# A change to a kernel

A Trainium2 kernel in raw Bass. Each change is traced through the code before it is run; then its result is given, and at the end why.

## The inputs

From the reference program:

~~~python
D_MODEL = 1024
BATCH = 1
SEQ = 256
DEPTH = 2
GRID_W = 64
NA_HEADS = 16
NA_HEAD_DIM = D_MODEL // NA_HEADS
WIN_H = 8
WIN_W = 16
GQA_Q_HEADS = 16
GQA_KV_HEADS = 4
GQA_HEAD_DIM = D_MODEL // GQA_Q_HEADS
ROPE_THETA = 10000.0
Q_BLOCK = 128
D_FF = D_MODEL * 7 // 2
N_EXPERTS = 8
TOP_K = 2
EPS = 1e-6
N_EVEN = (DEPTH + 1) // 2
N_ODD = DEPTH // 2
kernel_name = "hybrid_natten_axial_gqa_moe_encoder"
_drawn_inputs = setup_inputs
def setup_inputs(seed: int = 0) -> dict:
    key = jax.random.key(seed)
    ks = jax.random.split(key, 16)
    f32 = jnp.float32
    D = D_MODEL
    nq = GQA_Q_HEADS * GQA_HEAD_DIM
    nkv = GQA_KV_HEADS * GQA_HEAD_DIM
    def w(k, shape, fan_in):
        return jax.random.normal(k, shape, f32) * (fan_in ** -0.5)
    return {
        "x": jax.random.normal(ks[0], (BATCH, SEQ, D), f32),
        "norm_g": 1.0 + 0.05 * jax.random.normal(ks[1], (DEPTH, 4, D), f32),
        "na_w_qkv": w(ks[2], (N_EVEN, D, 3 * NA_HEADS * NA_HEAD_DIM), D),
        "na_rpb": 0.02 * jax.random.normal(ks[3], (N_EVEN, NA_HEADS, 2 * WIN_H - 1, 2 * WIN_W - 1), f32),
        "na_w_o": w(ks[4], (N_EVEN, NA_HEADS * NA_HEAD_DIM, D), NA_HEADS * NA_HEAD_DIM),
        "gqa_w_qkv": w(ks[5], (N_ODD, D, nq + 2 * nkv), D),
        "gqa_q_norm": 1.0 + 0.05 * jax.random.normal(ks[6], (N_ODD, GQA_HEAD_DIM), f32),
        "gqa_k_norm": 1.0 + 0.05 * jax.random.normal(ks[7], (N_ODD, GQA_HEAD_DIM), f32),
        "gqa_w_o": w(ks[8], (N_ODD, nq, D), nq),
        "ffn_w_gate": w(ks[9], (N_EVEN, D, D_FF), D),
        "ffn_w_up": w(ks[10], (N_EVEN, D, D_FF), D),
        "ffn_w_down": w(ks[11], (N_EVEN, D_FF, D), D_FF),
        "moe_w_router": w(ks[12], (N_ODD, D, N_EXPERTS), D),
        "moe_w_gate": w(ks[13], (N_ODD, N_EXPERTS, D, D_FF), D),
        "moe_w_up": w(ks[14], (N_ODD, N_EXPERTS, D, D_FF), D),
        "moe_w_down": w(ks[15], (N_ODD, N_EXPERTS, D_FF, D), D_FF),
    }
def setup_inputs(seed=0):
    import zlib
    import numpy as np
    out = dict(_drawn_inputs(seed))
    spreads = {}
    factors = {}
    for name, (base, spread) in spreads.items():
        noise = np.random.default_rng([zlib.crc32(name.encode()), seed]).standard_normal(out[name].shape)
        drawn = base * np.exp(spread * noise) if base else spread * noise
        out[name] = __import__('jax').numpy.asarray(drawn.astype(out[name].dtype))
    for name, factor in factors.items():
        out[name] = (out[name] * factor).astype(out[name].dtype)
    return out
~~~

## The kernel

This version passes the check below. Parts that the changes do not touch are left out, as marked.

~~~python
from contextlib import ExitStack
import numpy as np
import concourse.bass as bass
from concourse import mybir
F32 = mybir.dt.float32
F32R = mybir.dt.float32r
I32 = mybir.dt.int32
ACT = mybir.ActivationFunctionType
ALU = mybir.AluOpType
AX = mybir.AxisListType
P = 128
D = 1024
SEQ = 256
T = SEQ // P
KC = D // P
# ... lines 16 to 22 left out
D_FF = D * 7 // 2
E = 8
# ... lines 25 to 29 left out
NORM_HEADS = HEADS + KV_HEADS
MASKED = -1e30
COLS = 512
# ... lines 33 to 39 stand in the diff
O0 = Q0 + 2 * (3 * D // COLS)
F0 = O0 + 2 * (D // COLS)
Q1 = F0 + FFN_PIECES
O1 = Q1 + 2 * (QKV1 // COLS)
J0 = O1 + 2 * (D // COLS)
JOB_COLS = E + 1
C_IDENT, C_BEFORE, C_ONES, C_IOTA = 0, P, 2 * P, 3 * P
C_TRI = C_IOTA + SEQ
C_COS = C_TRI + E * E
C_SIN = C_COS + T * HD
C_ALL = C_SIN + T * HD
def constants():
# ... lines 52 to 56 left out
    c[:, C_TRI:C_TRI + E * E] = np.tril(np.ones((E, E)), -1).reshape(1, -1)
# ... lines 58 to 71 left out
def encoder_kernel(nc, x, norm_g, na_w_qkv, na_rpb, na_w_o, gqa_w_qkv, gqa_q_norm, gqa_k_norm, gqa_w_o,
# ... lines 73 to 75 left out
    with ctx:
        def sb(name, shape, dt=F32, scope=None):
            return (scope or ctx).enter_context(nc.sbuf_tensor(name, shape, dt))
# ... lines 79 to 84 left out
        nrm = sb("nrm", [P, T, D])
        act_hi = sb("act_hi", [P, KC, SEQ], F32R)
        act_lo = sb("act_lo", [P, KC, SEQ], F32R)
        gain = sb("gain", [P, 2, D])
        cst = sb("cst", [P, C_ALL])
        wr = sb("wr", [P, KC, E])
# ... lines 91 to 94 left out
        part, meansq, std, rstd = (small[:, 4 * i:4 * i + 2] for i in range(4))
# ... lines 96 to 120 left out
        layer1.close()
        attn.close()
        ffn = ExitStack()
        hid = sb("hid", [P, T, COLS], F32, ffn)
        sil = sb("sil", [P, T, COLS], F32, ffn)
        hT_hi = sb("hT_hi", [P, 2, T, PK * P], F32R, ffn)
        hT_lo = sb("hT_lo", [P, 2, T, PK * P], F32R, ffn)
        tok_hi = sb("tok_hi", [P, T, D], F32R, ffn)
        tok_lo = sb("tok_lo", [P, T, D], F32R, ffn)
        y_sb = sb("y_sb", [P, D], F32, ffn)
        routing = ExitStack()
        fT = sb("fT", [P, KC, SEQ], F32, routing)
        routing.close()
        second = ExitStack()
# ... lines 135 to 140 stand in the diff
        pick_gT = sb("pick_gT", [P, T, P], F32, ffn)
        logit = sb("logit", [P, T, E], F32, ffn)
        pair = sb("pair", [P, T, E, E], F32, ffn)
        pair2 = sb("pair2", [P, T, E, E], F32, ffn)
        chosen = sb("chosen", [P, T, E], F32, ffn)
        gate = sb("gate", [P, T, E], F32, ffn)
        pos = sb("pos", [P, T, E], F32, ffn)
        r8 = sb("r8", [P, 6, E], F32, ffn)
        r1 = sb("r1", [P, 16], F32, ffn)
        prod8 = sb("prod8", [P, T, E], F32, ffn)
# ... lines 151 to 153 left out
        wide = sb("wide", [P, E], I32, ffn)
        ffn.close()
        ps = ctx.enter_context(nc.psum_tensor("ps", [P, 8, COLS], F32))
        landed = [sem(f"piece_landed_{i}") for i in range(RAW)]
        hi_ready, lo_ready, piece_used = sem("hi_ready"), sem("lo_ready"), sem("piece_used")
        x_in, cst_in, gain_in = [sem("x_in_0"), sem("x_in_1")], sem("cst_in"), [sem("gain_in_0"), sem("gain_in_1")]
        bias_in, bias_masked, qk_gain_in, wr_in = sem("bias_in"), sem("bias_masked"), sem("qk_gain_in"), sem("wr_in")
        ident_in, gain_used = sem("ident_in"), sem("gain_used")
        sumsq_ready, meansq_ready, std_ready = sem("sumsq_ready"), sem("meansq_ready"), sem("std_ready")
        nrm_ready, nrm_turned, act_hi_ready, act_ready = (
            sem("nrm_ready"), sem("nrm_turned"), sem("act_hi_ready"), sem("act_ready"))
        h_ready, tile0_done, scaled_ready = sem("h_ready"), sem("tile0_done"), sem("scaled_ready")
# ... lines 166 to 175 left out
        tok_hi_ready, tok_ready, fT_ready, logits_ready = (
            sem("tok_hi_ready"), sem("tok_ready"), sem("fT_ready"), sem("logits_ready"))
        logits_kept, logits_exp, chosen_ready, pos_ready, wide_ready = (
            sem("logits_kept"), sem("logits_exp"), sem("chosen_ready"), sem("pos_ready"), sem("wide_ready"))
        cur_ready, pick_ready, gathered, x_hi_ready, x_ready = (
            sem("cur_ready"), sem("pick_ready"), sem("gathered"), sem("x_hi_ready"), sem("x_ready"))
        pick_turned, pickT_ready, y_kept, scattered, y_added = (
            sem("pick_turned"), sem("pickT_ready"), sem("y_kept"), sem("scattered"), sem("y_added"))
        pick2_ready, gathered2, x2_hi_ready, x2_ready, pick2_turned, pick2T_ready = (
            sem("pick2_ready"), sem("gathered2"), sem("x2_hi_ready"), sem("x2_ready"), sem("pick2_turned"),
# ... lines 186 to 225 left out
        PRODUCTS = {1: (O0, 0, F0), 3: (Q1 - 2, 4, Q1), 5: (O1, 0, J0)}
# ... lines 227 to 245 left out
        def _(sp):
            def load(n, src, job=0):
                if not isinstance(n, int) or n >= RAW or not isinstance(job, int):
                    sp.wait_ge(lo_ready, job * FFN_PIECES + n - RAW + 1)
# ... lines 250 to 260 left out
            for t in range(T):
                sp.wait_ge(h_ready, 4 * T - T + t + 1)
# ... lines 263 to 265 left out
        def _(pool):
            def load_gain(k):
# ... lines 268 to 270 left out
                pool.dma_start(gain[:, k % 2, :], g.to_broadcast([P, D])).then_inc(gain_in[k % 2], 16)
# ... lines 272 to 281 left out
            for a in range(2):
# ... lines 283 to 288 left out
                pool.wait_ge(bias_masked, 2 * a + 1)
                pool.affine_select(out=b[:, :, WIN_W:], in_=b[:, :, WIN_W:], compare_op=ALU.is_ge, fill=MASKED,
# ... lines 291 to 303 stand in the diff
            def split_until(end, job=None):
                for n in range(split_at[0], end):
                    base = 0 if job is None else job
                    act.wait_ge(landed[n % RAW], (base * (FFN_PIECES // RAW) + n // RAW + 1) * 16)
                    if n >= SPLIT:
                        act.wait_ge(piece_used, base * FFN_PIECES + n - SPLIT + 1)
                    act.activation(w_hi[:, n % SPLIT], raw[:, n % RAW], ACT.Copy).then_inc(hi_ready, 1)
                split_at[0] = end
# ... lines 312 to 317 left out
            def square_h(k, t):
# ... lines 319 to 321 left out
                else:
                    act.wait_ge(h_ready, T * (k // 2) - T + t + 1)
                act.activation(junk[:], h[:, t, :], ACT.Square, accum_out=sumsq[:, t, 0:1]).then_inc(sumsq_ready, 1)
            def square_product(k, t, j):
# ... lines 326 to 328 left out
                act.activation(junk[:, 0:COLS], ps[:, PRODUCTS[k][1] + 2 * t + j, :], ACT.Square,
                               accum_out=sumsq[:, t, j:j + 1]).then_inc(sumsq_ready, 1)
            def keep_turned(k, t):
                act.wait_ge(nrm_turned, T * (k // 2) + t + 1)
                bank = TURN_BANK[k] + 2 * t
                act.activation(act_hi[:, :, t * P:(t + 1) * P],
                               ps[:, bank:bank + 2, :].rearrange("p b (c n) -> p (b c) n", c=4), ACT.Copy
                               ).then_inc(act_hi_ready, 1)
            def norms(k):
                after = PRODUCTS[k][2]
                act.preload_act_table(ACT.Sqrt)
                if k == 3:
                    split_until(after + 1)
                square_product(k, 0, 0)
                if k != 3:
                    square_product(k, 1, 0)
                    split_until(after + 1)
                square_product(k, 0, 1)
                root(k, 0)
                square_h(k + 1, 0)
                root(k + 1, 0)
# ... lines 350 to 369 stand in the diff
                        act.activation(dst, src, ACT.Copy).then_inc(s["o_hi_ready"], 1)
                    if u < units:
# ... lines 372 to 380 left out
                    if 1 <= u <= units:
                        act.wait_ge(s["probs_turned"], u)
                        if u >= 3:
                            act.wait_ge(s["o_ready"], u - 2)
# ... lines 385 to 390 stand in the diff
                    last = first_piece(s) + 3
                    split_until(base + last + 3, job)
                    act.wait_ge(piece_used, pieces + (base + last + 1))
                    act.activation(sil[:], ps[:, 0:4:2, :], ACT.Silu).then_inc(s_of["silu"], 1)
                    if s > 0:
                        split_until(base + min(last + 4, FFN_PIECES), job)
                    act.wait_ge(s_of["turned"], steps + s + 1)
                    act.activation(hT_hi[:, s % 2], ps[:, 0:4:2, :], ACT.Copy).then_inc(s_of["hT_hi"], 1)
                split_until(base + FFN_PIECES, job)
# ... lines 400 to 403 left out
            for t in range(T):
                keep_turned(0, t)
                split_until(t + 1)
            for j in range(6):
                split_until(min(Q0 + 2 * j + 2 + 2, O0))
                act.wait_ge(piece_used, Q0 + 2 * j + 2)
                b = 4 * (j % 2)
                if j < 4:
# ... lines 412 to 416 left out
                    else:
                        act.activation(kT[:, chunks, :], ps[:, b:b + 4, 0:SEQ], ACT.Copy).then_inc(qkv_kept[0], 1)
# ... lines 419 to 429 left out
            def keep_heads(j):
# ... lines 431 to 433 left out
                act.activation(dst.rearrange("p c (t n) -> p c t n", t=T), src, ACT.Copy).then_inc(heads_kept, 1)
            for j in range(3):
                heads = KV_HEADS if j == 0 else 8
                split_until(min(Q1 + 2 * j + 4, O1))
                act.wait_ge(piece_used, Q1 + 2 * j + 2)
# ... lines 439 to 443 left out
                act.activation(qkv[:, :, c0:c0 + COLS], ps[:, 2 * j:2 * j + 2, :], ACT.Copy).then_inc(qkv_kept[1], 1)
# ... lines 445 to 449 left out
            keep_heads(2)
            attention(1, O1)
# ... lines 452 to 464 stand in the diff
            act.preload_act_table(ACT.Silu)
            def keep_gathered(j, bank=6):
                act.wait_ge(gathered, j + 1)
                act.activation(slots(act_hi, 0), gathered_in(bank), ACT.Copy).then_inc(x_hi_ready, 1)
            def start_job(j):
                split_at[0] = J0 + SPLIT if isinstance(j, int) else J0
# ... lines 471 to 477 stand in the diff
                start_job(j)
                act.sem_inc(pick2T_ready, 1)
                act.sem_inc(x2_hi_ready, 1)
                for s in range(STEPS):
                    split_until(J0 + 6 * s + (4 if s else 6), j)
                    act.wait_ge(piece_used, j * FFN_PIECES + (J0 + first_piece(s) + 4))
                    act.activation(sil[:, 0, :], ps[:, 2 * (s % 2), :], ACT.Silu).then_inc(fj["silu"], 1)
                    split_until(J0 + min(6 * s + 8, FFN_PIECES), j)
# ... lines 486 to 493 stand in the diff
                act.activation(pick_gT2[:], ps[:, 1, 0:T * P].rearrange("p (t n) -> p t n", t=T), ACT.Copy
                               ).then_inc(pick2T_ready, 1)
                act.wait_ge(gathered2, j + 1)
                act.activation(slots(act_hi, 1), gathered_in(6), ACT.Copy).then_inc(x2_hi_ready, 1)
                swiglu_both_tiles(J0, fj, j)
# ... lines 499 to 505 stand in the diff
            with act.Fori(1, E) as j:
                by_width(act, j, wide_job, narrow_job)
            act.preload_act_table(ACT.Sqrt)
            for t in range(T):
                free_junk(7, t, 0)
                act.wait_ge(y_added, E * T + t + 1)
                act.activation(junk[:], nrm[:, t, :], ACT.Square, accum_out=sumsq[:, t, 0:1]).then_inc(sumsq_ready, 1)
                root(7, t)
        @block.vector
        def _(dve):
            split_at = [0]
            links = [0]
            def link(ins):
                links[0] += 1
                ins.then_inc(dve_chain, 1)
                dve.wait_ge(dve_chain, links[0])
            def split_until(end, job=None):
                for n in range(split_at[0], end):
                    base = 0 if job is None else job
                    dve.wait_ge(hi_ready, base * FFN_PIECES + n + 1)
                    dve.tensor_tensor(w_lo[:, n % SPLIT], raw[:, n % RAW], w_hi[:, n % SPLIT].bitcast(F32),
                                      ALU.subtract).then_inc(lo_ready, 1)
                split_at[0] = end
# ... lines 529 to 539 left out
            def normalise(k, t):
                inverse(k, t)
                dve.scalar_tensor_tensor(nrm[:, t, :], h[:, t, :], rstd[:, t:t + 1], gain[:, 0, :],
                                         ALU.mult, ALU.mult).then_inc(nrm_ready, 1)
            def keep_turned(k, t):
# ... lines 545 to 547 left out
                dve.tensor_tensor(act_lo[:, :, tok], ps[:, bank:bank + 2, :].rearrange("p b (c n) -> p (b c) n", c=4),
                                  act_hi[:, :, tok].bitcast(F32), ALU.subtract).then_inc(act_ready, 1)
            def norms(k):
                n, bank, after = PRODUCTS[k]
                def scale(t, j):
                    dve.wait_ge(sumsq_ready, SUMS[k, t, j])
                    cols = slice(j * COLS, (j + 1) * COLS)
                    dve.tensor_tensor(nrm[:, t, cols], ps[:, bank + 2 * t + j, :], gain[:, 1, cols], ALU.mult
                                      ).then_inc(scaled_ready, 1)
                    if j == 0:
                        link(dve.tensor_scalar(part[:, t:t + 1], sumsq[:, t, 0:1], 1.0 / D, EPS, ALU.mult, ALU.add))
                def add(t, beside=lambda: None):
# ... lines 560 to 564 left out
                    dve.wait_ge(scaled_ready, 2 * T * (k // 2) + done)
                    dve.scalar_tensor_tensor(h[:, t, :], nrm[:, t, :], rstd[:, t:t + 1], h[:, t, :],
                                             ALU.mult, ALU.add).then_inc(h_ready, 1)
                    dve.wait_ge(h_ready, T * (k // 2) + t + 1)
                dve.wait_ge(gain_in[1], 16 * (k // 2 + 1))
                dve.wait_ge(gain_in[0], 16 * ((k + 1) // 2 + 1))
                if k == 3:
                    split_until(after + 1)
                scale(0, 0)
                if k != 3:
                    scale(1, 0)
                    split_until(after + 1)
                add(0)
                mean_square(k + 1, 0)
                normalise(k + 1, 0)
# ... lines 580 to 586 stand in the diff
                dve.sem_inc(gain_used, 2)
                split_until(after + SPLIT)
                if k != 5:
                    keep_turned(k + 1, 1)
            def attention(i, following):
# ... lines 592 to 598 stand in the diff
                        banks = ps[:, 2 * (u % 2):2 * (u % 2) + 2, :]
                        if i == 0:
                            if u >= 2:
                                dve.wait_ge(s["probs_turned"], u - 1)
                            for q in range(4):
                                par, b = q // 2, q % 2
                                link_max = dve.tensor_tensor_reduce(
                                    sc[:, u % 2, q, :], banks[:, par, b * SEQ:(b + 1) * SEQ],
                                    bias[:, 4 * a + par + 2 * b, 2 - 2 * t:6 - 2 * t, :].rearrange("p i n -> p (i n)"),
                                    1.0, -3e38, ALU.add, ALU.max, pmax[:, u % 2, q:q + 1])
                            link_max.then_inc(s["biased"], 1)
                            dve.wait_ge(s["biased"], u + 1)
                            dve.tensor_scalar(nmax[:, u % 2, :], pmax[:, u % 2, :], -1.0, None, ALU.mult
# ... lines 612 to 615 left out
                    if 1 <= u <= units:
                        half = (u - 1) % 2
                        dve.wait_ge(s["exp_ready"], u)
                        link(dve.reciprocal(rsums[:, half, :], psums[:, half, :]))
                        for q in range(4):
                            last = dve.tensor_scalar(sc[:, half, q, :], sc[:, half, q, :], rsums[:, half, q:q + 1],
                                                     None, ALU.mult)
                        last.then_inc(s["probs_ready"], 1)
                    if u >= 3:
                        dve.wait_ge(s["o_hi_ready"], u - 2)
# ... lines 626 to 631 stand in the diff
                for g, scale in enumerate((HD ** -0.5, 1.0)):
                    for t in range(T):
                        cos = cst[:, C_COS + t * HD:C_COS + (t + 1) * HD]
# ... lines 635 to 637 left out
                        link(dve.scalar_tensor_tensor(qk_cos[:, g, t, :], cos, scale, qk_gain[:, g, :],
                                                      ALU.mult, ALU.mult))
                        for b in range(2):
                            link(dve.scalar_tensor_tensor(swapped[:, :, b, :], sin[:, :, b, :], scale,
                                                          other[:, :, 1 - b, :], ALU.mult, ALU.mult))
            def rotate_heads(j):
# ... lines 644 to 650 left out
                link(dve.tensor_reduce(head_ss[:, j, :, 0:n], rb, AX.X, ALU.add))
                dve.tensor_scalar(head_ms[:, j, :, 0:n], head_ss[:, j, :, 0:n], 1.0 / HD, EPS, ALU.mult, ALU.add
# ... lines 653 to 674 left out
            def swiglu_both_tiles(base, s_of, job=None):
                steps = 0 if job is None else job * STEPS
                for s in range(STEPS):
# ... lines 678 to 680 left out
                    dve.tensor_tensor(hid[:], sil[:], ps[:, 1:4:2, :], ALU.mult).then_inc(s_of["hid"], 1)
# ... lines 682 to 694 left out
            dve.wait_ge(nrm_ready, T)
            dve.sem_inc(gain_used, 1)
            for t in range(T):
                keep_turned(0, t)
                split_until(t + 1)
            split_until(O0)
            dve.wait_ge(bias_masked, 4)
            attention(0, O0)
            split_until(F0)
# ... lines 704 to 707 left out
            for j in range(3):
                split_until(min(Q1 + 2 * j + 4, O1))
                rotate_heads(j)
# ... lines 711 to 716 stand in the diff
            tri = cst[:, C_TRI:C_TRI + E * E]
            lj = logit[:].unsqueeze(2).to_broadcast([P, T, E, E])
            le = logit[:].unsqueeze(3).to_broadcast([P, T, E, E])
            dve.tensor_tensor(pair[:], lj, le, ALU.is_gt)
            link(dve.tensor_tensor(pair2[:], lj, le, ALU.is_equal))
            link(dve.tensor_tensor(pair2[:].rearrange("p t e j -> p t (e j)"), pair2[:].rearrange("p t e j -> p t (e j)"),
                                   tri.unsqueeze(1).to_broadcast([P, T, E * E]), ALU.mult))
            link(dve.tensor_tensor(pair[:], pair[:], pair2[:], ALU.add))
            link(dve.tensor_reduce(prod8[:], pair[:], AX.X, ALU.add))
# ... lines 726 to 728 left out
            link(dve.tensor_tensor(gate[:], gate[:], chosen[:], ALU.mult))
            link(dve.tensor_reduce(r1[:, 2:2 + T], gate[:], AX.X, ALU.add))
            link(dve.reciprocal(r1[:, 4:4 + T], r1[:, 2:2 + T]))
            for t in range(T):
                link(dve.tensor_scalar(job_gate[:, t, 0:E], gate[:, t, :], r1[:, 4 + t:5 + t], None, ALU.mult))
            dve.wait_ge(pos_ready, 1)
            link(dve.scalar_tensor_tensor(pos[:], ps[:, 1, 0:T * E].rearrange("p (t e) -> p t e", t=T), 1.0,
                                          chosen[:], ALU.add, ALU.mult))
            dve.tensor_scalar(wide[:], ps[:, 1, T * E:(T + 1) * E], float(P), None, ALU.is_gt).then_inc(wide_ready, 1)
            dve.tensor_scalar(job_pos[:, :, 0:E], pos[:], -1.0, None, ALU.add)
            dve.memset(job_pos[:, :, E:JOB_COLS], -1.0)
            link(dve.memset(job_gate[:, :, E:JOB_COLS], 0.0))
            def one_hot(first_slot, ready):
                iota = cst[:, C_IOTA + first_slot:C_IOTA + first_slot + P]
# ... lines 743 to 748 stand in the diff
                if used is not None:
                    dve.wait_ge(used, j)
# ... lines 751 to 754 left out
                one_hot(0, pick_ready)
            def keep_gathered(j, bank=6):
                dve.wait_ge(x_hi_ready, j + 1)
# ... lines 758 to 765 stand in the diff
                first = isinstance(j, int)
                split_at[0] = J0 + SPLIT if first else J0
                split_until(J0 + SPLIT, j)
                if not first:
                    dve.wait_ge(y_added, T * j)
                    add_outputs(j - 1)
            def narrow_job(j):
                start_job(j)
                dve.sem_inc(pick2_ready, 4)
                dve.sem_inc(x2_ready, 1)
                for s in range(STEPS):
                    split_until(J0 + 6 * s + (4 if s else 6), j)
                    dve.wait_ge(fj["silu"], j * STEPS + s + 1)
                    dve.tensor_tensor(hid[:, 0, :], sil[:, 0, :], ps[:, 2 * (s % 2) + 1, :], ALU.mult
                                      ).then_inc(fj["hid"], 1)
                    if s == STEPS - 1:
                        build_pick(j + 1, pick_turned)
                    split_until(J0 + min(6 * s + 8, FFN_PIECES), j)
                    dve.wait_ge(fj["hT_hi"], j * STEPS + s + 1)
                    dve.tensor_tensor(hT_lo[:, 0, 0, :], ps[:, 2 * (s % 2), :], hT_hi[:, 0, 0, :].bitcast(F32),
                                      ALU.subtract).then_inc(fj["hT"], 1)
                keep_gathered(j + 1)
            def wide_job(j):
                start_job(j)
                dve.wait_ge(pick_turned, j + 1)
                one_hot(P, pick2_ready)
                dve.wait_ge(x2_hi_ready, j + 1)
                dve.tensor_tensor(slots(act_lo, 1), gathered_in(6), slots(act_hi.bitcast(F32), 1), ALU.subtract
                                  ).then_inc(x2_ready, 1)
# ... lines 795 to 804 stand in the diff
                dve.memset(nrm[:, t, :], 0.0).then_inc(y_added, 1)
            keep_gathered(0)
            by_width(dve, 0, wide_job, narrow_job)
            with dve.Fori(1, E) as j:
                by_width(dve, j, wide_job, narrow_job)
            dve.wait_ge(y_added, E * T)
# ... lines 811 to 821 stand in the diff
                wh, wl = w_hi[:, slot, b, :], w_lo[:, slot, b, :]
                pe.matmul(out, hi, wh, start=start, stop=False)
                pe.matmul(out, hi, wl, start=False, stop=False)
                return pe.matmul(out, lo, wh, start=False, stop=stop)
            def take(n, job=None):
                pe.wait_ge(lo_ready, (0 if job is None else job * FFN_PIECES) + n + 1)
            def turn_norm(k, t):
                if k == 0 and t == 0:
                    pe.wait_ge(ident_in, 16)
                pe.wait_ge(nrm_ready, T * (k // 2) + t + 1)
                for c in range(KC):
                    ins = pe.transpose(ps[:, TURN_BANK[k] + 2 * t + c // 4, (c % 4) * P:(c % 4 + 1) * P],
                                       nrm[:, t, c * P:(c + 1) * P], ident)
                ins.then_inc(nrm_turned, 1)
            def token_blocks(n, half, t, bank):
                for b in range(PK):
                    c = PK * half + b
                    tok = slice(t * P, (t + 1) * P)
                    last = product(ps[:, bank, :], act_hi[:, c, tok], act_lo[:, c, tok], n % SPLIT, b,
                                   c == 0, c == KC - 1)
                return last
            def two_pieces(n, banks, job=None):
                for half in range(2):
# ... lines 845 to 847 left out
                    last.then_inc(piece_used, 1)
            def two_pieces_turning(n, banks, k):
                turn_norm(k, 0)
                pe.wait_ge(act_ready, T * (k // 2) + 1)
                for t in range(T):
# ... lines 853 to 855 left out
                    for half in range(2):
# ... lines 857 to 859 left out
                        if t == 1:
                            last.then_inc(piece_used, 1)
            def output_product(n):
                two_pieces(n, lambda t: 2 * t)
                for t in range(T):
                    for half in range(2):
# ... lines 866 to 868 left out
                        if t == 1:
                            last.then_inc(piece_used, 1)
# ... lines 871 to 922 left out
            def swiglu_both_tiles(base, s_of, first_gate, first_up, job=None):
                steps = 0 if job is None else job * STEPS
                for s in range(STEPS):
# ... lines 926 to 933 left out
                    if s >= 1:
# ... lines 935 to 937 left out
                        last.then_inc(piece_used, 1)
# ... lines 939 to 943 left out
                    if s >= 1:
# ... lines 945 to 947 left out
                        last.then_inc(piece_used, 1)
# ... lines 949 to 951 left out
            for j in range(4):
                if j >= 2:
                    pe.wait_ge(qkv_kept[0], j - 1)
                for half in range(2):
# ... lines 956 to 966 left out
                    last.then_inc(piece_used, 1)
# ... lines 968 to 976 left out
            for t in range(T):
                for half in range(2):
# ... lines 979 to 982 left out
                    last.then_inc(tile0_done if t == 0 else piece_used, 1)
# ... lines 984 to 1005 left out
            attention(1, lambda head: head // 4,
                      lambda c, head: qkv[:, c, v_at + (head // 4) * HD:v_at + (head // 4 + 1) * HD],
# ... lines 1008 to 1018 stand in the diff
            last.then_inc(logits_ready, 1)
            pe.wait_ge(chosen_ready, 1)
            before, ones = cst[:, C_BEFORE:C_BEFORE + P], cst[:, C_ONES:C_ONES + P]
            pe.matmul(ps[:, 1, 0:E], before, chosen[:, 0, :], start=True, stop=True)
            pe.matmul(ps[:, 1, E:2 * E], ones, chosen[:, 0, :], start=True, stop=False)
            pe.matmul(ps[:, 1, E:2 * E], before, chosen[:, 1, :], start=False, stop=True)
            pe.matmul(ps[:, 1, 2 * E:3 * E], ones, chosen[:, 0, :], start=True, stop=False)
            pe.matmul(ps[:, 1, 2 * E:3 * E], ones, chosen[:, 1, :], start=False, stop=True).then_inc(pos_ready, 1)
            def gather_slots(banks, signal):
                for c in range(KC):
                    o = ps[:, banks[c // 4], (c % 4) * P:(c % 4 + 1) * P]
                    for t in range(T):
                        pe.matmul(o, tok_hi[:, t, c * P:(c + 1) * P], pick[:, t, :], start=(t == 0), stop=False)
                        last = pe.matmul(o, tok_lo[:, t, c * P:(c + 1) * P], pick[:, t, :], start=False,
# ... lines 1033 to 1041 stand in the diff
            def scatter(parts):
                for t, bank in enumerate((4, 2)):
                    for half in range(2):
                        for i, (to_token, y) in enumerate(parts):
# ... lines 1046 to 1052 stand in the diff
                pe.sem_inc(pick2_turned, 1)
                for s in range(STEPS):
                    n = J0 + first_piece(s)
                    q = 2 * (s % 2)
                    if s == 1:
                        pe.wait_ge(y_added, T * j + T)
                    for m in range(4):
# ... lines 1060 to 1062 left out
                        token_blocks(n + m, m % 2, 0, q + m // 2).then_inc(piece_used, 1)
                        if m == 1 and s >= 1:
                            turn_hidden(j, s - 1)
                    if s >= 1:
                        pe.wait_ge(fj["hT"], j * STEPS + s)
                        for half in range(2):
                            take(n + 4 + half, j)
                            down_blocks(n + 4 + half, s - 1, half, 0, 0, 4).then_inc(piece_used, 1)
                turn_hidden(j, STEPS - 1)
                gather(j + 1)
                pe.wait_ge(fj["hT"], j * STEPS + STEPS)
                for half in range(2):
# ... lines 1075 to 1092 stand in the diff
                        token_blocks(n + half, half, 1, 2).then_inc(piece_used, 1)
                pe.wait_ge(x_ready, j + 1)
                swiglu_both_tiles(J0, fj, first_gate, lambda: pe.wait_ge(pick2T_ready, j + 1), j)
                pe.wait_ge(fj["hT"], j * STEPS + STEPS)
                gather(j + 1, (1, 3))
                for half in range(2):
                    n = J0 + FFN_PIECES - 2 + half
                    take(n, j)
                    for t in range(T):
# ... lines 1102 to 1110 stand in the diff
                    last = pe.transpose(ps[:, 2 * (s % 2), b * P:(b + 1) * P], hid[:, 0, b * P:(b + 1) * P], ident)
# ... lines 1112 to 1118 stand in the diff
                by_width(pe, j, wide_job, narrow_job)
_INS = ["x", "norm_g", "na_w_qkv", "na_rpb", "na_w_o", "gqa_w_qkv", "gqa_q_norm", "gqa_k_norm", "gqa_w_o",
        "ffn_w_gate", "ffn_w_up", "ffn_w_down", "moe_w_router", "moe_w_gate", "moe_w_up", "moe_w_down"]
def kernel(**inputs):
# ... lines 1123 to 1132 left out
    args.append(nc.dram_tensor("out_0", (1, SEQ, D), F32, kind="ExternalOutput").ap())
# ... lines 1134 to 1136 left out
~~~

## The check

Each version is built for the chip and then run in the instruction-level simulator with its race detector on. The run must end, and the outputs must be finite and agree with the reference within bounds. A version can fail by a data race, a semaphore race, a deadlock, NaN or inf, wrong values, a read of memory that it has not written, or a refusal by the build. The simulator fills memory that was never written with NaN and refuses most reads of bytes that still belong to an earlier tile.

## Change 1, to the kernel above

~~~diff
--- before.py
+++ after.py
@@ -33,7 +33,6 @@
 PK = 4
 RAW = 6
 SPLIT = 3
-SPLIT_UNIT = 3
 STEPS = D_FF // COLS
 FFN_PIECES = 6 * STEPS
 Q0 = 0
@@ -135,6 +134,9 @@
         y_sb2 = sb("y_sb2", [P, D], F32, second)
         pick_gT2 = sb("pick_gT2", [P, T, P], F32, second)
         second.close()
+        last = ExitStack()
+        scaled_sum = sb("scaled_sum", [P, T, D], F32, last)
+        last.close()
         ffn.enter_context(nc.sbuf_tensor("under_fT", [P, KC, SEQ], F32))
         pick = sb("pick", [P, T, P], F32R, ffn)
         pick_g = sb("pick_g", [P, T, P], F32, ffn)
@@ -291,13 +293,13 @@
                                    base=WIN_W // 2 - 1 - WIN_W + GRID_W - 1, pattern=[[0, rows], [-1, edge]],
                                    channel_multiplier=-1).then_inc(bias_masked, 1)
             pool.dma_start(cst[:, P:], consts[:, P:]).then_inc(cst_in, 16)
+            pool.dma_start(wr[:], moe_w_router[0].rearrange("(b p) e -> p b e", p=P)).then_inc(wr_in, 16)
             for k in range(2, 5):
                 load_gain(k)
             for i, g in enumerate((gqa_q_norm, gqa_k_norm)):
                 pool.dma_start(qk_gain[:, i, :], g.to_broadcast([P, HD])).then_inc(qk_gain_in, 16)
             for k in range(5, 8):
                 load_gain(k)
-            pool.dma_start(wr[:], moe_w_router[0].rearrange("(b p) e -> p b e", p=P)).then_inc(wr_in, 16)
         @block.scalar
         def _(act):
             split_at = [0]
@@ -350,20 +352,31 @@
                 if k == 3:
                     square_product(k, 1, 0)
                 square_product(k, 1, 1)
-                if k != 5:
+                if k == 5:
+                    keep_fT(0)
+                else:
                     keep_turned(k + 1, 0)
                 root(k, 1)
-                split_until(after + 2)
+                if k != 5:
+                    split_until(after + 2)
                 square_h(k + 1, 1)
                 root(k + 1, 1)
+                if k == 5:
+                    keep_fT(1)
                 split_until(after + SPLIT)
                 if k != 5:
                     keep_turned(k + 1, 1)
+            def keep_fT(t):
+                act.wait_ge(nrm_turned, T * 3 + t + 1)
+                act.activation(fT[:, :, t * P:(t + 1) * P],
+                               ps[:, 4 + 2 * t:6 + 2 * t, :].rearrange("p b (c n) -> p (b c) n", c=4), ACT.Copy
+                               ).then_inc(fT_ready, 1)
+                act.wait_ge(nrm_ready, T * 3 + t + 1)
+                act.activation(tok_hi[:, t, :], nrm[:, t, :], ACT.Copy).then_inc(tok_hi_ready, 1)
             def attention(i, following):
                 s = att[i]
                 units = 2 * HEADS // 4
                 for u in range(units + 3):
-                    split_until(max(following, min(following + u - SPLIT_UNIT, following + SPLIT)))
                     if u >= 3:
                         act.wait_ge(s["o_ready"], u - 2)
                         dst, src = outputs(i, u - 3, act_hi)
@@ -385,6 +398,8 @@
                         act.activation(pT[:, (u - 1) % 2].rearrange("p a n -> p (a n)"),
                                        ps[:, 4:6, :].rearrange("p b n -> p (b n)"), ACT.Copy
                                        ).then_inc(s["pT_ready"], 1)
+                    if u < SPLIT:
+                        split_until(following + u + 1)
             def swiglu_both_tiles(base, s_of, job=None):
                 pieces, steps = (0, 0) if job is None else (job * FFN_PIECES, job * STEPS)
                 for s in range(STEPS):
@@ -452,13 +467,6 @@
             split_until(J0)
             norms(5)
             act.preload_act_table(ACT.Exp)
-            for t in range(T):
-                act.wait_ge(nrm_turned, T * 3 + t + 1)
-                act.activation(fT[:, :, t * P:(t + 1) * P],
-                               ps[:, 4 + 2 * t:6 + 2 * t, :].rearrange("p b (c n) -> p (b c) n", c=4), ACT.Copy
-                               ).then_inc(fT_ready, 1)
-            for t in range(T):
-                act.activation(tok_hi[:, t, :], nrm[:, t, :], ACT.Copy).then_inc(tok_hi_ready, 1)
             act.wait_ge(logits_kept, 1)
             for t in range(T):
                 act.activation(gate[:, t, :], logit[:, t, :], ACT.Exp, bias=r1[:, t:t + 1]).then_inc(logits_exp, 1)
@@ -471,7 +479,7 @@
                 split_until(J0 + SPLIT, j)
                 act.wait_ge(pick_turned, j + 1)
                 if not isinstance(j, int):
-                    act.wait_ge(scattered, j)
+                    act.wait_ge(scattered, T * j)
                 act.activation(pick_gT[:], ps[:, 1, 0:T * P].rearrange("p (t n) -> p t n", t=T), ACT.Copy
                                ).then_inc(pickT_ready, 1)
             def narrow_job(j):
@@ -486,8 +494,10 @@
                     act.wait_ge(fj["turned"], j * STEPS + s + 1)
                     act.activation(hT_hi[:, 0, 0, :], ps[:, 2 * (s % 2), :], ACT.Copy).then_inc(fj["hT_hi"], 1)
                 keep_gathered(j + 1)
-                act.wait_ge(piece_used, j * FFN_PIECES + (J0 + FFN_PIECES))
-                act.activation(y_sb[:], ps[:, 4:6, :].rearrange("p b n -> p (b n)"), ACT.Copy).then_inc(y_kept, 1)
+                for half in range(2):
+                    act.wait_ge(piece_used, j * FFN_PIECES + (J0 + FFN_PIECES - 1 + half))
+                    act.activation(y_sb[:, half * COLS:(half + 1) * COLS], ps[:, 4 + half, :], ACT.Copy
+                                   ).then_inc(y_kept, 1)
             def wide_job(j):
                 start_job(j)
                 act.wait_ge(pick2_turned, j + 1)
@@ -499,7 +509,7 @@
                 keep_gathered(j + 1, 1)
                 act.wait_ge(piece_used, j * FFN_PIECES + (J0 + FFN_PIECES))
                 act.activation(y_sb[:], ps[:, 4:6, :].rearrange("p b n -> p (b n)"), ACT.Copy)
-                act.activation(y_sb2[:], ps[:, 6:8, :].rearrange("p b n -> p (b n)"), ACT.Copy).then_inc(y_kept, 1)
+                act.activation(y_sb2[:], ps[:, 6:8, :].rearrange("p b n -> p (b n)"), ACT.Copy).then_inc(y_kept, 2)
             keep_gathered(0)
             act.wait_ge(wide_ready, 1)
             by_width(act, 0, wide_job, narrow_job)
@@ -580,7 +590,8 @@
                 if k == 3:
                     scale(1, 0)
                 add(1, lambda: k != 5 and keep_turned(k + 1, 0))
-                split_until(after + 2)
+                if k != 5:
+                    split_until(after + 2)
                 mean_square(k + 1, 1)
                 normalise(k + 1, 1)
                 dve.wait_ge(nrm_ready, T * ((k + 1) // 2 + 1))
@@ -592,7 +603,6 @@
                 s = att[i]
                 units = 2 * HEADS // 4
                 for u in range(units + 3):
-                    split_until(max(following, min(following + u - SPLIT_UNIT, following + SPLIT)))
                     if u < units:
                         a, t = u // 2, u % 2
                         dve.wait_ge(s["scores_ready"], u + 1)
@@ -626,6 +636,8 @@
                         lo, src = outputs(i, u - 3, act_lo)
                         hi, _ = outputs(i, u - 3, act_hi.bitcast(F32))
                         dve.tensor_tensor(lo, src, hi, ALU.subtract).then_inc(s["o_split"], 1)
+                    if 1 <= u <= SPLIT:
+                        split_until(following + u)
             def head_tables():
                 dve.wait_ge(cst_in, 16)
                 dve.wait_ge(qk_gain_in, 32)
@@ -711,6 +723,10 @@
             attention(1, O1)
             split_until(J0)
             norms(5)
+            for t in range(T):
+                dve.wait_ge(tok_hi_ready, t + 1)
+                dve.tensor_tensor(tok_lo[:, t, :], nrm[:, t, :], tok_hi[:, t, :].bitcast(F32), ALU.subtract
+                                  ).then_inc(tok_ready, 1)
             dve.wait_ge(logits_ready, 1)
             link(dve.tensor_copy(logit[:], ps[:, 0, 0:T * E].rearrange("p (t e) -> p t e", t=T)))
             dve.tensor_reduce(r1[:, 0:T], logit[:], AX.X, ALU.max, negate=True).then_inc(logits_kept, 1)
@@ -743,6 +759,7 @@
                 for t in range(T):
                     dve.tensor_scalar(pick[:, t, :], iota, cur[:, 0, t:t + 1], None, ALU.is_equal
                                       ).then_inc(ready, 1)
+                for t in range(T):
                     dve.tensor_scalar(pick_g[:, t, :], iota, cur[:, 0, t:t + 1], cur[:, 1, t:t + 1],
                                       ALU.is_equal, ALU.mult).then_inc(ready, 1)
             def build_pick(j, used=None):
@@ -758,8 +775,8 @@
                 dve.tensor_tensor(slots(act_lo, 0), gathered_in(bank), slots(act_hi.bitcast(F32), 0),
                                   ALU.subtract).then_inc(x_ready, 1)
             def add_outputs(j):
-                dve.wait_ge(scattered, j + 1)
                 for t, b in enumerate((4, 2)):
+                    dve.wait_ge(scattered, T * j + (t + 1))
                     dve.tensor_tensor(nrm[:, t, :], nrm[:, t, :],
                                       ps[:, b:b + 2, :].rearrange("p b n -> p (b n)"), ALU.add).then_inc(y_added, 1)
             def start_job(j):
@@ -795,10 +812,6 @@
                 swiglu_both_tiles(J0, fj, j)
                 keep_gathered(j + 1, 1)
             build_pick(0)
-            for t in range(T):
-                dve.wait_ge(tok_hi_ready, t + 1)
-                dve.tensor_tensor(tok_lo[:, t, :], nrm[:, t, :], tok_hi[:, t, :].bitcast(F32), ALU.subtract
-                                  ).then_inc(tok_ready, 1)
             dve.wait_ge(nrm_turned, 4 * T)
             dve.wait_ge(tok_ready, T)
             for t in range(T):
@@ -811,11 +824,14 @@
             add_outputs(E - 1)
             dve.wait_ge(gain_in[1], 16 * 4)
             for t in range(T):
+                dve.wait_ge(y_added, (E + 1) * T - T + t + 1)
+                dve.tensor_tensor(scaled_sum[:, t, :], nrm[:, t, :], gain[:, 1, :], ALU.mult).then_inc(scaled_ready, 1)
+            for t in range(T):
                 mean_square(7, t)
                 inverse(7, t)
-                link(dve.scalar_tensor_tensor(nrm[:, t, :], nrm[:, t, :], rstd[:, t:t + 1], gain[:, 1, :],
-                                              ALU.mult, ALU.mult))
-                dve.tensor_tensor(h[:, t, :], h[:, t, :], nrm[:, t, :], ALU.add).then_inc(h_ready, 1)
+                dve.wait_ge(scaled_ready, 2 * T * 3 + t + 1)
+                dve.scalar_tensor_tensor(h[:, t, :], scaled_sum[:, t, :], rstd[:, t:t + 1], h[:, t, :],
+                                         ALU.mult, ALU.add).then_inc(h_ready, 1)
         @block.tensor
         def _(pe):
             def product(out, hi, lo, slot, b, start, stop):
@@ -1008,11 +1024,10 @@
                       last_heads)
             pe.wait_ge(att[1]["o_split"], 8)
             output_product(O1)
+            pe.wait_ge(wr_in, 16)
             for t in range(T):
                 turn_norm(6, t)
-            pe.wait_ge(wr_in, 16)
-            pe.wait_ge(fT_ready, T)
-            for t in range(T):
+                pe.wait_ge(fT_ready, t + 1)
                 for c in range(KC):
                     last = pe.matmul(ps[:, 0, t * E:(t + 1) * E], fT[:, c, t * P:(t + 1) * P], wr[:, c, :],
                                      start=(c == 0), stop=(c == KC - 1))
@@ -1033,9 +1048,10 @@
                                          stop=(t == T - 1))
                 last.then_inc(signal, 1)
             def gather(j, banks=(6, 7)):
-                pe.wait_ge(pick_ready, 4 * j + 4)
+                pe.wait_ge(pick_ready, 4 * j + T)
                 gather_slots(banks, gathered)
-            def turn_pick(signal):
+            def turn_pick(signal, ready, j):
+                pe.wait_ge(ready, 4 * j + 4)
                 for t in range(T):
                     last = pe.transpose(ps[:, 1, t * P:(t + 1) * P], pick_g[:, t, :], ident)
                 last.then_inc(signal, 1)
@@ -1046,7 +1062,7 @@
                             last = pe.matmul(ps[:, bank + half, :], to_token[:, t, :],
                                              y[:, half * COLS:(half + 1) * COLS],
                                              start=(i == 0), stop=(i == len(parts) - 1))
-                last.then_inc(scattered, 1)
+                    last.then_inc(scattered, 1)
             def narrow_job(j):
                 pe.wait_ge(x_ready, j + 1)
                 pe.sem_inc(gathered2, 1)
@@ -1075,18 +1091,18 @@
                     n = J0 + FFN_PIECES - 2 + half
                     take(n, j)
                     down_blocks(n, STEPS - 1, half, 0, 0, 4).then_inc(piece_used, 1)
-                pe.wait_ge(y_kept, j + 1)
+                pe.wait_ge(y_kept, 2 * j + 2)
                 scatter([(pick_gT, y_sb)])
-                turn_pick(pick_turned)
+                turn_pick(pick_turned, pick_ready, j + 1)
             def wide_job(j):
                 def first_gate(n):
                     for half in range(2):
                         take(n + half, j)
                         token_blocks(n + half, half, 0, 0)
-                    pe.wait_ge(pick2_ready, 4 * j + 4)
+                    pe.wait_ge(pick2_ready, 4 * j + T)
                     gather_slots((6, 7), gathered2)
                     pe.wait_ge(pickT_ready, j + 1)
-                    turn_pick(pick2_turned)
+                    turn_pick(pick2_turned, pick2_ready, j)
                     pe.wait_ge(y_added, T * j + T)
                     pe.wait_ge(x2_ready, j + 1)
                     for half in range(2):
@@ -1102,9 +1118,9 @@
                         last = down_blocks(n, STEPS - 1, half, (STEPS - 1) % 2, t, 4 + 2 * t)
                     last.then_inc(piece_used, 1)
                 pe.wait_ge(x_ready, j + 2)
-                pe.wait_ge(y_kept, j + 1)
+                pe.wait_ge(y_kept, 2 * j + 2)
                 scatter([(pick_gT, y_sb), (pick_gT2, y_sb2)])
-                turn_pick(pick_turned)
+                turn_pick(pick_turned, pick_ready, j + 1)
             def turn_hidden(j, s):
                 pe.wait_ge(fj["hid"], j * STEPS + s + 1)
                 for b in range(PK):
@@ -1112,7 +1128,7 @@
                 last.then_inc(fj["turned"], 1)
             pe.wait_ge(tok_ready, T)
             gather(0)
-            turn_pick(pick_turned)
+            turn_pick(pick_turned, pick_ready, 0)
             pe.wait_ge(wide_ready, 1)
             by_width(pe, 0, wide_job, narrow_job)
             with pe.Fori(1, E) as j:
~~~

### Trace

Step 1, the hunks in order.
- `SPLIT_UNIT` is removed.
- `scaled_sum` [P,T,D] opens and closes in scope `last`, before `under_fT`.
- The `wr` DMA moves ahead of `load_gain(2..7)`.
- ACT `norms(5)` calls a new `keep_fT(t)`: fT, tok_hi, banks 4-7, `fT_ready`, `tok_hi_ready`. `split_until(after + 2)` is skipped for k=5.
- Attention splits move to the unit ends on ACT and DVE (`landed`, `hi_ready`, `lo_ready`, `piece_used`).
- `scattered` counts T per job.
- `y_kept` counts 2 per job, and narrow y_sb is copied by halves from banks 4 and 5.
- DVE builds tok_lo before `logits_ready`.
- `one_hot` emits both `pick` tiles, then both `pick_g` tiles.
- `add_outputs` waits per tile.
- The final norm uses `scaled_sum` and `scaled_ready`.
- PE interleaves turns and logits, `gather` waits 4j+2, and `turn_pick` waits 4j+4.

Step 2, space and the name `last`. fT, `under_fT` and `scaled_sum` are each 8 KiB (2048 fp32) per partition and start at one address, since `routing`, `second` and `last` close before the next opens. The peak does not grow. Do inner functions confuse their `last` with the ExitStack? `scatter`, `turn_pick`, `gather_slots` and the logits loop assign `last` before using it, so it is local there. `SPLIT_UNIT` has no remaining printed use; left-out lines cannot be checked.

Step 3, the `wr` DMA. `wr` lives in `ctx`, has its own semaphore `wr_in`, and PE does `pe.wait_ge(wr_in, 16)` before the first logits matmul. The moved DMA waits on nothing later.

Step 4, ACT attention splits. For piece n, ACT waits `piece_used` >= n-2. With following=O0=12, u=0,1,2 handle pieces 12,13,14, needing 10,11,12. Could PE deliver 12 only after attention? ACT already waited `piece_used, Q0 + 2 * j + 2` at j=5, which is 12. For i=1, O1=Q1+6, and ACT waited Q1+6 at j=2. No split therefore waits on attention work. The raw loads need `lo_ready` >= n-5, at most following-3, which DVE has already given.

Step 5, DVE attention splits. At u=1 DVE waits `hi_ready` following+1, given at the end of ACT's u=0. ACT's u=0 needs the DVE unit 0 maximum, issued earlier. At u=2 ACT needs `probs_turned` 2, hence `probs_ready` 2, which DVE increments in its u=2 before its split. At u=3 DVE's split needs ACT's end of u=2, and ACT's u=2 needs nothing from DVE's u=3. No cycle. Both engines leave at following+3, as before, and later calls start from there. DVE writes w_lo only after `hi_ready`, which already carries the `piece_used` wait.

Step 6, `norms(5)` for a cycle. DVE `normalise(6,0)` raises `nrm_ready` to 7. PE, after `output_product(O1)`, turns tile 0 and raises `nrm_turned` to 7. ACT's `keep_fT(0)` then writes fT tile 0 and tok_hi tile 0. Next ACT runs `root(5,1)`, which DVE's `add(1)` needs; nothing in `keep_fT(0)` needs `add(1)`. PE waits `fT_ready` 1, multiplies, then turns tile 1 on `nrm_ready` 8. ACT's `keep_fT(1)` follows `root(6,1)`, and DVE's `normalise(6,1)` needs only that root. DVE then waits for the splits J0+1 and J0+2, which ACT makes after `keep_fT(1)`; PE's path to `nrm_turned` 8 needs no J0 piece. It closes.

Step 7, banks there. Tile 0 logits write bank 0 while norm 5 continues. Bank 0 held product tile 0, half 0. ACT read it in `square_product(5,0,0)` before `keep_fT(0)`, and DVE read it in `scale(0,0)` before `normalise(6,0)`. The remaining reader of the product, DVE's `scale(1, 1)`, uses bank 3. The Trainium skill's PSUM page says a `first_mm` clears bits over the whole bank in the written quadrants; tile 1's first matmul comes after tile 0's group has ended, so nothing accumulates across it. Transposes of tile 1 go to banks 6-7, while ACT's read of 4-5 was already awaited by `fT_ready`.

Step 8, fT and tok_hi overlay the closed attention scopes. Are the old readers done? PE waited `o_split` 8 before the output product, and `nrm_turned` follows that. DVE's attention reads precede its `nrm_ready`. tok_lo is written after `tok_hi_ready`. The nrm memset still waits `nrm_turned` 8 and `tok_ready` 2. `keep_fT` is defined before `norms` is first called. Copy under the Sqrt table matches what `keep_turned` does, and the skill says copy is in every set. Where junk lives is left out; its writes are unchanged in order.

Step 9, pick counts. Job j starts with `pick_ready` at 4j; 4j+2 means both `pick` tiles, 4j+4 both `pick_g` tiles. `gather` reads only `pick`; `turn_pick` reads `pick_g` and waits 4j+4. Can `pick` be overwritten under `gather(j)`? `build_pick(j+1, pick_turned)` waits for the turn of j, issued on PE after `gather(j)`. In wide jobs `one_hot(P, ...)` waits `pick_turned` j+1, and `pick2_turned` follows the second gather. For j=0 PE waits 2 then 4; for j=7 the closing turn waits 36, supplied by `build_pick(8)`, within JOB_COLS=9.

Step 10, `y_kept`. Narrow: two increments of 1; wide: one of 2; PE waits 2j+2, so job 0 gives 2 and job 7 gives 16. Is bank 4 complete at the first half's wait? `piece_used` reaches J0+jF+F-1 after half 0 of the last `down_blocks`. A down piece is 4 row blocks by 512 columns, and the hidden step has exactly 4 blocks, so `half` selects the output columns and bank 4+half; the body of `down_blocks` is left out. ACT then reads bank 4 while PE writes bank 5. y_sb is next rewritten after start_job's `scattered` wait. `.then_inc(y_kept, 2)` is on an engine instruction; the skill's overview says compute semaphores increment by 1. The printed passing code raises compute semaphores by 2 and 4, but through `sem_inc`. Some doubt about a refusal stays open.

Step 11, `scattered`. It is 2 per job; ACT waits 2j before rewriting pick_gT, and `add_outputs(j)` waits 2j+1, then 2j+2. With t=0, DVE reads banks 4-5 while PE writes 2-3, different banks. The next job's use of banks 2-5 is behind `y_added` 2j+2. No other wait on `scattered` is printed.

Step 12, the tail. `y_added` is 2 from memsets plus 16 from eight jobs, so 18; DVE waits 17 and 18, matching `(E + 1) * T - T + t + 1`. `scaled_ready` has 4 from each of norms 1, 3 and 5, so 12; the waits are 13 and 14. `scaled_sum` covers y_sb2 and pick_gT2, whose last PE reads precede `scattered` 16, waited in `add_outputs(7)`. Every byte of it is written before it is read. ACT squares nrm while DVE only reads nrm. (nrm·gain)·rstd+h has the same value as before, up to rounding. `h_ready` reaches 8, SP's last wait.

Step 13, weighing. No fault was found. The riskiest new access is the tile 0 logits matmul into bank 0 during norm 5, closed by `pe.wait_ge(fT_ready, t + 1)` behind `normalise(6, 0)`. The remaining doubts are the increment by 2 and the unseen bodies of `down_blocks` and `free_junk`. The forecast is that it passes.

Verdict before the run: it passes the check (chance of passing: 86 in 100).

### Result

The version passed the check.

## Why change 1 passed

A near version deadlocked:

~~~text
DeadlockException: Deadlock detected!
simulate(): machine quiescent with 9 timeline(s) still parked — deadlock:
  Core 0: DVE waits for ACT, ACT waits for PE, PE waits for PL, PL waits for DVE.
  The program has branches, so an instruction said to be still to come may never run.
  Core 0: DVE is stuck at I-2668 (Reciprocal, kernel.py:549): std_ready (Sem122) is 12 and must be >= 13. ACT I-1053 (Activation, kernel.py:316) would add 1, but comes 2 instructions after I-1049, where ACT is stuck; 3 more instructions would add to it.
[cut]
~~~

From that version to this one:

~~~diff
--- before.py
+++ after.py
@@ -294,4 +294,5 @@
                                    channel_multiplier=-1).then_inc(bias_masked, 1)
             pool.dma_start(cst[:, P:], consts[:, P:]).then_inc(cst_in, 16)
+            pool.dma_start(wr[:], moe_w_router[0].rearrange("(b p) e -> p b e", p=P)).then_inc(wr_in, 16)
             for k in range(2, 5):
                 load_gain(k)
@@ -300,5 +301,4 @@
             for k in range(5, 8):
                 load_gain(k)
-            pool.dma_start(wr[:], moe_w_router[0].rearrange("(b p) e -> p b e", p=P)).then_inc(wr_in, 16)
         @block.scalar
         def _(act):
~~~

The easiest place to break was `pe.wait_ge(wr_in, 16)`, now issued before `turn_norm(6, t)` while `norms(5)` still runs. ACT needs that turn inside `norms(5)`: `keep_fT(0)` waits `nrm_turned` 7 and stands before `root(5, 1)`. DVE needs `root(5, 1)` before it reaches `dve.sem_inc(gain_used, 2)`.

The near version issued the `wr` DMA last on Pool, after `load_gain(5)` to `load_gain(7)`. The message closes the ring: "DVE waits for ACT, ACT waits for PE, PE waits for PL, PL waits for DVE". DVE wanted `std_ready` 13. Earlier roots give 2 (norm 0), 4 (`norms(1)`), 4 (`norms(3)`), then `root(5, 0)` and `root(6, 0)`, so 12; the 13th is `root(5, 1)`, behind `keep_fT(0)`. The body of `load_gain` is left out, so Pool's wait is likely on `gain_used`.

Placed right after the `cst` load and before `load_gain(2)`, the `wr` load depends on none of those gain waits. `wr` has its own buffer in `ctx`, so nothing else need hold it back. The rule comes from the code and the message: a DMA queued behind a blocked wait of its issuing engine cannot start. In the kernel before the change the late load was harmless, because PE turned both tiles before waiting for `wr_in`, and ACT ran `fT` after `norms(5)`.

The trace in hindsight. The forecast was right. Step 3 decided it, in one clause: the moved DMA "waits on nothing later". It did not say that the old position would close a cycle, and step 6, which looked for one, had PE turn tile 0 "after `output_product(O1)`" without counting the `wr_in` wait between them. Step 13 ranked the logits matmul as riskiest instead of that wait. One count is loose: step 11 puts the next job's use of banks 2-5 behind `y_added` 2j+2, which holds only if j is that next job's own number; in the j of `add_outputs(j)` the wait is for 2j+4. Step 10 leaned on the left-out `down_blocks`, step 8 left junk's place open, step 2 and step 13 named unseen lines. The pass settles that the builder accepts `.then_inc(y_kept, 2)` and that the simulator found no race in the half copies; a chip run of either is not run.

To carry over. When a wait moves ahead of work that other engines need, follow the awaited DMA back along its issuing engine's queue and check that no wait in front of it depends on that same work.
